# Second operand sum of the middle gate/up pairs moved from an accumulating DMA to the Vector engine, with new per-quad counts and a new semaphore

A Trainium2 kernel in raw Bass, reviewed for correctness before it was run.

## The reference

~~~python
import math
import jax, jax.numpy as jnp
from jax import lax
import numpy as np
D_MODEL = 2048
BATCH = 1
SEQ = 256
DEPTH = 2
N_DIFF_HEADS = 8
DIFF_HEAD_DIM = 64
DIFF_V_DIM = 2 * DIFF_HEAD_DIM
ATTN_WIDTH = N_DIFF_HEADS * DIFF_V_DIM
CONV_WIDTH = D_MODEL - ATTN_WIDTH
CONV_K = 3
IN_PROJ_WIDTH = 3 * ATTN_WIDTH + 3 * CONV_WIDTH
D_FF = -(-8 * D_MODEL // (3 * 256)) * 256
ROPE_THETA = 10000.0
EPS = 1e-6
Q_BLOCK = 128
kernel_name = 'hybrid_diffattn_shortconv_encoder'
def rmsnorm(t, g):
    tf = t.astype(jnp.float32)
    tf = tf * lax.rsqrt(jnp.mean(tf * tf, axis=-1, keepdims=True) + EPS)
    return (tf * g.astype(jnp.float32)).astype(t.dtype)
def rope_tables(seq):
    pos = jnp.arange(seq, dtype=jnp.float32)
    inv_freq = ROPE_THETA ** (-jnp.arange(0, DIFF_HEAD_DIM, 2, dtype=jnp.float32) / DIFF_HEAD_DIM)
    ang = pos[:, None] * inv_freq[None, :]
    return jnp.cos(ang)[:, None, :], jnp.sin(ang)[:, None, :]
def apply_rope(t, cos, sin):
    tf = t.astype(jnp.float32)
    t1, t2 = jnp.split(tf, 2, axis=-1)
    return jnp.concatenate([t1 * cos - t2 * sin, t2 * cos + t1 * sin], axis=-1).astype(t.dtype)
def diff_attention(q, k, v, lam):
    b, s = q.shape[0], q.shape[1]
    nb = s // Q_BLOCK
    scale = DIFF_HEAD_DIM ** -0.5
    qf = (q.astype(jnp.float32) * scale).reshape(b, nb, Q_BLOCK, 2 * N_DIFF_HEADS, DIFF_HEAD_DIM)
    qf = qf.transpose(1, 0, 2, 3, 4)
    kf = k.astype(jnp.float32)
    def one_block(qb):
        sc = jnp.einsum('bqhd,bkhd->bhqk', qb, kf)
        p = jax.nn.softmax(sc, axis=-1).reshape(b, N_DIFF_HEADS, 2, Q_BLOCK, s)
        w = p[:, :, 0] - lam * p[:, :, 1]
        return jnp.einsum('bhqk,bkhe->bqhe', w.astype(v.dtype), v)
    o = lax.map(one_block, qf)
    return o.transpose(1, 0, 2, 3, 4).reshape(b, s, N_DIFF_HEADS, DIFF_V_DIM)
def short_gated_conv(gate_b, gate_c, u, w):
    z = gate_c * u
    zp = jnp.pad(z, ((0, 0), (1, 1), (0, 0)))
    y = zp[:, :-2] * w[0] + zp[:, 1:-1] * w[1] + zp[:, 2:] * w[2]
    return gate_b * y
def setup_inputs(seed: int = 0) -> dict:
    key = jax.random.key(seed)
    ks = jax.random.split(key, 15)
    f32 = jnp.float32
    nrm = lambda k, shape, s: jax.random.normal(k, shape, f32) * s
    return {
        'x': nrm(ks[0], (BATCH, SEQ, D_MODEL), 1.0),
        'norm_mix': 1.0 + nrm(ks[1], (DEPTH, D_MODEL), 0.02),
        'w_in': nrm(ks[2], (DEPTH, D_MODEL, IN_PROJ_WIDTH), D_MODEL ** -0.5),
        'lambda_q1': nrm(ks[3], (DEPTH, DIFF_HEAD_DIM), 0.1),
        'lambda_k1': nrm(ks[4], (DEPTH, DIFF_HEAD_DIM), 0.1),
        'lambda_q2': nrm(ks[5], (DEPTH, DIFF_HEAD_DIM), 0.1),
        'lambda_k2': nrm(ks[6], (DEPTH, DIFF_HEAD_DIM), 0.1),
        'subln': 1.0 + nrm(ks[7], (DEPTH, DIFF_V_DIM), 0.02),
        'conv_w': nrm(ks[8], (DEPTH, CONV_K, CONV_WIDTH), CONV_K ** -0.5),
        'w_out': nrm(ks[9], (DEPTH, D_MODEL, D_MODEL), D_MODEL ** -0.5),
        'norm_ffn': 1.0 + nrm(ks[10], (DEPTH, D_MODEL), 0.02),
        'w_gate': nrm(ks[11], (DEPTH, D_MODEL, D_FF), D_MODEL ** -0.5),
        'w_up': nrm(ks[12], (DEPTH, D_MODEL, D_FF), D_MODEL ** -0.5),
        'w_down': nrm(ks[13], (DEPTH, D_FF, D_MODEL), D_FF ** -0.5),
        'norm_final': 1.0 + nrm(ks[14], (D_MODEL,), 0.02),
    }
def reference(x, norm_mix, w_in, lambda_q1, lambda_k1, lambda_q2, lambda_k2, subln,
              conv_w, w_out, norm_ffn, w_gate, w_up, w_down, norm_final):
    b, s, _ = x.shape
    cos, sin = rope_tables(s)
    splits = [ATTN_WIDTH, 2 * ATTN_WIDTH, 3 * ATTN_WIDTH,
              3 * ATTN_WIDTH + CONV_WIDTH, 3 * ATTN_WIDTH + 2 * CONV_WIDTH]
    for l in range(DEPTH):
        lam_init = 0.8 - 0.6 * math.exp(-0.3 * l)
        h = rmsnorm(x, norm_mix[l])
        proj = h @ w_in[l]
        q, k, v, gate_b, gate_c, u = jnp.split(proj, splits, axis=-1)
        q = apply_rope(q.reshape(b, s, 2 * N_DIFF_HEADS, DIFF_HEAD_DIM), cos, sin)
        k = apply_rope(k.reshape(b, s, 2 * N_DIFF_HEADS, DIFF_HEAD_DIM), cos, sin)
        v = v.reshape(b, s, N_DIFF_HEADS, DIFF_V_DIM)
        lam = (jnp.exp(jnp.sum(lambda_q1[l].astype(jnp.float32) * lambda_k1[l].astype(jnp.float32)))
               - jnp.exp(jnp.sum(lambda_q2[l].astype(jnp.float32) * lambda_k2[l].astype(jnp.float32)))
               + lam_init)
        o_attn = diff_attention(q, k, v, lam)
        o_attn = (rmsnorm(o_attn, subln[l]) * (1.0 - lam_init)).reshape(b, s, ATTN_WIDTH)
        o_conv = short_gated_conv(gate_b, gate_c, u, conv_w[l])
        x = x + jnp.concatenate([o_attn.astype(x.dtype), o_conv.astype(x.dtype)], axis=-1) @ w_out[l]
        h = rmsnorm(x, norm_ffn[l])
        x = x + (jax.nn.silu(h @ w_gate[l]) * (h @ w_up[l])) @ w_down[l]
    return rmsnorm(x, norm_final)
_drawn_inputs = setup_inputs
def setup_inputs(seed=0):
    import zlib
    import numpy as np
    out = dict(_drawn_inputs(seed))
    spreads = {}
    factors = {'subln': 4.078, 'norm_ffn': 3.237, 'norm_final': 2.782}
    for name, (base, spread) in spreads.items():
        noise = np.random.default_rng([zlib.crc32(name.encode()), seed]).standard_normal(out[name].shape)
        drawn = base * np.exp(spread * noise) if base else spread * noise
        out[name] = __import__('jax').numpy.asarray(drawn.astype(out[name].dtype))
    for name, factor in factors.items():
        out[name] = (out[name] * factor).astype(out[name].dtype)
    return out
~~~

## The kernel before

This version passed the check below.

Parts that the change does not touch are left out, as marked.

~~~python
import math
import numpy as np
from concourse import mybir
import concourse.bass as bass
F32 = mybir.dt.float32
F32R = mybir.dt.float32r
BF16 = mybir.dt.bfloat16
ALU = mybir.AluOpType
ACT = mybir.ActivationFunctionType
AX_X = mybir.AxisListType.X
P = 128
S = 256
QT = S // P
DM = 2048
DEPTH = 2
HEADS = 8
HD = 64
AW = HEADS * 2 * HD
CW = DM - AW
FF = -(-8 * DM // (3 * 256)) * 256
EPS = 1e-6
THETA = 10000.0
KT = DM // P
FT = FF // P
CT = CW // P
COLS = 512
BT = COLS // P
NCH = DM // COLS
UNIT_KT = 2
LOAD_KT = 2 * UNIT_KT
NRAW = 4
NRAW_GU = NRAW + 2
SPLIT_TILES = 10
FINAL_UNITS = 3
UNITS = KT // UNIT_KT
DUNITS = FT // UNIT_KT
FIRST_UNITS = 4
NQK = 2 * AW // COLS
NV = AW // COLS
NG = CW // COLS
NGU = 2 * FF // COLS
NORMS = 2 * DEPTH + 1
GU_SEVENS = 5
DOWN_SEVENS = 10
FORM_BATCH = 2
GU_BATCHES = -(-GU_SEVENS // FORM_BATCH)
OUT_BATCHES = GU_BATCHES - 1
GU_FIRST_ORDER = [("left", 4), ("right", 4), ("left", 5), ("first", 0), ("first", 1), ("second", 0), ("first", 2),
                  ("right", 5), ("second", 1), ("first", 3), ("left", 6), ("second", 2), ("right", 6), ("second", 3),
                  ("left", 7), ("right", 7)]
GU_FOUR_ORDER = [("left", 4), ("right", 4), ("first", 0), ("first", 1), ("left", 5), ("second", 0), ("first", 2),
                 ("right", 5), ("second", 1), ("first", 3), ("left", 6), ("second", 2), ("right", 6), ("second", 3),
                 ("left", 7), ("right", 7)]
GU_FIVE_ORDER = [("left", 5), ("right", 5), ("first", 0), ("first", 1), ("left", 6), ("second", 0), ("first", 2),
                 ("right", 6), ("second", 1), ("first", 3), ("second", 2), ("first", 4), ("second", 3), ("second", 4),
                 ("left", 7), ("right", 7)]
GU_FIRST_TILES = [0, 2, 5, 7, 0, 3, 5, 7, 0, 2, 4, 6, 0, 2, 4, 6, 8, 0, 2, 4]
GU_FIVE_TILES = [8, 6, 3, 0, 8, 6, 3, 0, 8, 5, 3, 0, 8, 6, 3, 0, 8, 6, 2, 4, 0]
GU_FOUR_TILES = [7, 2, 4, 7, 0, 2, 4, 6, 0, 2, 4, 6, 0, 2, 4, 6, 8, 0, 2, 4]
GU_FIVES = range(1, NGU // 2 - 2)
GU_FOUR = NGU // 2 - 2
POOL_UNIT = 4
POOL_FIRST = [("right", 7)]
POOL_FIVE = [('left', 5), ('right', 5), ('right', 7)]
POOL_NOT = [('left', p) for p in GU_FIVES if p != GU_FIVES[0]]
SECOND_AHEAD = (1, 2, 3, 4)
AHEAD_ALWAYS = ([("v", 0, 1, 2), ("v", 1, 1, 2), ("gate", 0, 1, 4)]
                + [("gate", i, k, after) for i in range(1, 3 * NG) for k, after in ((1, 2), (1, 3))[:1 + (i in SECOND_AHEAD)]]
                + [("out", 0, 1, 2), ("out", 1, 1, 2), ("out", 2, 1, 2), ("out", 3, 1, 2)])
AHEAD = [AHEAD_ALWAYS, AHEAD_ALWAYS]
PREPARED = [([(p, 4) for p in GU_FIVES] + [(p, 0) for p in GU_FIVES])[:len(ahead)] for ahead in AHEAD]
AHEAD = [ahead[:len(prepared)] for ahead, prepared in zip(AHEAD, PREPARED)]
PREPARED = [sorted(prepared) for prepared in PREPARED]
GU_LAST_ORDER = [("left", 2), ("left", 3), ("right", 2), ("right", 3), ("first", 0), ("left", 4), ("right", 4),
                 ("second", 0), ("first", 1), ("left", 5), ("right", 5), ("second", 1),
                 ("left", 6), ("left", 7), ("right", 6), ("right", 7)]
DOWN_BATCHES = DOWN_SEVENS // FORM_BATCH
FIRST_BATCHES = DOWN_BATCHES - 1
PLAIN_TAIL = (DUNITS - 2, DUNITS - 1)
DOWN_TURNS = [
# ... lines 81 to 85 left out
LAST_TURNS = [((), (10,)), ((0,), (11,)), ((1,), (12,)), ((2,), (13,)), ((3,), (14,)), ((4, 5), (15,)),
              ((6, 7), (16,)), ((8, 9), (17,)), ((), (18,)), ((), (19,) + PLAIN_TAIL)]
FORM_TURN = 4
# ... lines 89 to 98 left out
OUT_ORDER = [0, 1, 2, 3, 4, 5, 8, 9, 10, 11, 6, 7, 12, 13, 14, 15]
C_MIX = 0
C_FFN = C_MIX + DEPTH * KT
C_CONV = C_FFN + DEPTH * KT
C_SUB = C_CONV + DEPTH * 3 * CT
N_CONST = C_SUB + DEPTH
class Load:
    def __init__(self, plan, place, half, whole=True):
        self.place, self.half = place, half
        prior = plan.at_place[place]
        self.before = [prior[h] for h in ((0, 1) if whole else (half,)) if prior[h] is not None]
        if whole and half == 1:
            self.before = []
# ... lines 112 to 154 left out
FOLD_STEPS = {"gu": 3, "down": 6}
FORM_STEPS = 4
class Pair:
    def __init__(self, plan, i, blocks, order, turns=None):
        self.name, self.i, self.blocks, self.order, self.turns = blocks[0].name, i, blocks, order, turns
        self.layer = blocks[0].layer
        self.number, self.fold0 = plan.pair_count, plan.fold_steps
        plan.pair_count += 1
        plan.fold_steps += FOLD_STEPS[self.name]
        for name, tiles in ((GU_FIRST_ORDER, GU_FIRST_TILES), (GU_FIVE_ORDER, GU_FIVE_TILES), (GU_FOUR_ORDER, GU_FOUR_TILES)):
            if order is name:
                plan.given = list(tiles)
        self.quads = {}
        self.first, self.fours = order is GU_FIRST_ORDER, order in (GU_FIRST_ORDER, GU_FOUR_ORDER)
        self.five = order is GU_FIVE_ORDER
        self.quad_loads = {}
        if self.fours:
            self.load_four(plan)
        for part, k in order:
            if part == "first":
                q = self.quads[k] = Quad(self, k)
                q.prepared = self.name == "gu" and (i, k) in PREPARED[self.layer]
                q.loads = self.quad_loads[k] if self.fours else plan.next_place()
                if not q.prepared:
                    q.number = plan.quads
                    plan.quads += 1
                    plan.places[q.raw()] += 1
                    q.added = plan.places[q.raw()]
                q.joint = self.five or self.fours
                q.split = [plan.split_unit(q.loads, t) for t in ((3,) if q.joint else (2, 1))]
            elif part == "second":
                q = self.quads[k]
                q.sum_loads = plan.next_place() if q.prepared else q.loads
                q.split += [plan.split_unit(q.sum_loads, 2), plan.split_unit(q.sum_loads, 2)]
            else:
                plan.unit(blocks[part == "right"], k, by_pool=self.five and (part, k) in POOL_FIVE and (part, i) not in POOL_NOT or self.first and (part, k) in POOL_FIRST
                          or self.fours and not self.first and k == POOL_UNIT)
        self.sums_taken = plan.taken[max(q.split[-1] for q in self.quads.values())][1]
    def load_four(self, plan):
        def place_of_units(k, place):
            for half, block in enumerate(self.blocks):
                block.load[k] = Load(plan, place, half)
        def place_of_quad(k, place):
            self.quad_loads[k] = [Load(plan, place, 0), Load(plan, place, 1)]
        if self.first:
            a, d, b, c = plan.rotation
        else:
            a, b, c, d = plan.rotation
        place_of_units(4, a)
        place_of_quad(0, b)
        place_of_quad(1, c)
        place_of_units(5, d)
        place_of_quad(2, a)
        self.blocks[0].load[6] = Load(plan, d, 0, whole=False)
        place_of_quad(3, b)
        self.blocks[1].load[6] = Load(plan, d, 1, whole=False)
        place_of_units(7, c)
        plan.rotation = [a, d, b, c]
class Plan:
    def __init__(self):
        self.tiles = self.lows = self.units_taken = self.quads = self.pair_count = self.fold_steps = 0
        self.ready_at = []
        self.by_dve = self.by_pool = 0
        self.stores = [0] * NRAW
        self.taken = []
        self.span, self.after = [], []
        self.next_tile, self.given, self.tile_held = 0, [], [-1] * SPLIT_TILES
        self.rotation, self.half_load = list(range(NRAW)), None
        self.at_place = [[None, None] for _ in range(NRAW_GU)]
        self.places = [0] * NRAW_GU
        self.emptied = []
        self.blocks = []
        self.by = {}
        self.pairs = {}
        for layer in range(DEPTH):
            for name, n, by_tokens, units in (("qk", NQK, False, UNITS), ("v", NV, True, UNITS),
                                              ("gate", 3 * NG, False, UNITS), ("out", NCH, True, UNITS),
                                              ("gu", NGU, True, UNITS), ("down", NCH, True, DUNITS)):
                made = []
                for i in range(n):
                    b = Block(self, layer, name, i, by_tokens, units)
                    self.by[layer, name, i] = b
                    made.append(b)
                    if name not in ("gu", "down"):
                        self.blocks.append(b)
                        for k in range(units):
                            self.unit(b, k)
                            for number, place in enumerate(AHEAD[layer]):
                                if place[:3] == (name, i, k):
                                    b.ahead.setdefault(k, []).append(Ahead(self, layer, number))
                    elif i % 2:
                        if name == "gu":
                            if i // 2 == GU_FIVES[0]:
                                self.rotation = list(range(NRAW, NRAW_GU)) + self.rotation
                            elif i // 2 == GU_FOUR:
                                self.emptied.append([[load.last for load in self.at_place[place]]
                                                     for place in range(NRAW, NRAW_GU)])
                                self.rotation = [place for place in self.rotation if place < NRAW]
                            pair = Pair(self, i // 2, made[-2:], GU_FIVE_ORDER if i // 2 in GU_FIVES
# ... lines 254 to 291 left out
    def unit(self, block, k, by_pool=False):
        if block.first_unit is None:
            block.first_unit = k
        if k not in block.load:
            if self.half_load is None:
                block.load[k], self.half_load = self.next_place()
# ... lines 298 to 300 left out
def build_program(nc, x, x_t_d, w_in, w_out, w_gu, w_down, consts_d, lambdas_d, tables_d, ident_d, gain_d, out):
# ... lines 302 to 318 left out
    resid = put("resid", [P, QT, DM], F32)
    raw_gu = at("raw_gu", [P, NRAW_GU - NRAW, LOAD_KT, COLS], F32, resid_at)
    sums_kept = nc.dram_tensor("sums_kept", (DEPTH, max(map(len, PREPARED)), P, LOAD_KT, COLS), F32, kind="Internal").ap()
    resid_kept = nc.dram_tensor("resid_kept", (DEPTH, P, QT, DM), F32, kind="Internal").ap()
# ... lines 323 to 379 left out
    FORM = 16 * P
    FORMS = {"gu": 4, "down": 3}
    DOWN_FORM = FORMS["down"] * 4 * P * FORM_BATCH
    form_at = {"down": [(xg_at + 2 * DOWN_FORM * b, xg_at + DOWN_FORM * (2 * b + 1), FORM_BATCH)
                        for b in range(DOWN_BATCHES)],
               "gu": [(shared_end - 4 * FORM * (b + 1), shared_end - 4 * FORM * b - 2 * FORM, min(FORM_BATCH, GU_SEVENS - FORM_BATCH * b))
                      for b in range(GU_BATCHES)]}
    form_hi, form_lo, form_sum = ({n: [at(f"form_{part}_{n}{b}", [P, quads, FORMS[n], P], kind, places[place])
                                       for b, (*places, quads) in enumerate(form_at[n])] for n in form_at}
                                  for part, kind, place in (("hi", F32R, 0), ("lo", F32R, 1), ("sum", F32, 1)))
    gate_up = at("gate_up", [P, FT, COLS], F32, shared)
    final_gain = at("final_gain", [P, DM], F32, xg_at)
    bank = [nc.alloc_psum_tensor(f"bank{i}", [P, COLS], F32) for i in range(8)]
    SCORE = [bank[4], bank[5]]
    TURN = bank[6]
    MIX = bank[7]
    XT = [bank[4 + i] for i in range(BT)]
    SUM_A, SUM_AH, SUM_BHA, SUM_BH = bank[4], bank[5], bank[6], bank[7]
    F_E, F_S3, F_S2, F_S4 = range(4)
    GATE_UP = {(0, 0): 0, (0, 1): 1, (1, 0): 3, (1, 1): 2}
    RMS = bank[6]
    sem = nc.alloc_semaphore
    raw_landed = [[sem(f"raw_landed{i}_{half}") for half in range(2)] for i in range(NRAW_GU)]
    first_half_landed = [sem(f"first_half_landed{k}") for k in range(FIRST_UNITS)]
    x_t_landed = [sem(f"x_t_landed{k}") for k in range(UNITS)]
# ... lines 405 to 417 left out
    scores_done = sem("scores_done")
    turned = sem("turned")
    heads_mixed = sem("heads_mixed")
    heads_turned = sem("heads_turned")
    hi_ready = sem("hi_ready")
    first_half_hi = sem("first_half_hi")
    low_copied = sem("low_copied")
    xg_hi = sem("xg_hi")
    squared = sem("squared")
    lam_exped = sem("lam_exped")
    silu_done = sem("silu_done")
    hidden_turned = sem("hidden_turned")
    hidden_hi = sem("hidden_hi")
    conv_mid = sem("conv_mid")
    conv_hi = sem("conv_hi")
    probs_done = sem("probs_done")
    wt_copied = sem("wt_copied")
    o_squared = sem("o_squared")
    o_hi = sem("o_hi")
    out_ready_2 = sem("out_ready_2")
    form_his = sem("form_his")
    h_landed = [sem(f"h_landed{i}") for i in range(NRAW_GU)]
    b_added = [sem(f"b_added{i}") for i in range(NRAW_GU)]
    sum_step = sem("sum_step")
    sums_made = sem("sums_made")
    sums_stored = [sem(f"sums_stored{i}") for i in range(NRAW)]
    resid_out = sem("resid_out")
    resid_back = sem("resid_back")
    sum_copied = sem("sum_copied")
    weights_ready = sem("weights_ready")
    pool_weights_ready = sem("pool_weights_ready")
    first_half_ready = sem("first_half_ready")
    bank_free = sem("bank_free")
    set_up = sem("set_up")
    warm_set = sem("warm_set")
    lam_step = sem("lam_step")
    xg_ready = sem("xg_ready")
    ms_step = sem("ms_step")
    ms_ready = sem("ms_ready")
    rms_copied = sem("rms_copied")
    tables_ready = sem("tables_ready")
    rope_step = sem("rope_step")
    rope_done = sem("rope_done")
    gate_stored = sem("gate_stored")
    z_ready = sem("z_ready")
    conv_step = sem("conv_step")
    conv_ready = sem("conv_ready")
# ... lines 465 to 483 left out
    lo_bits = lambda ap: ap.bitcast(F32)
    def raw_place(place):
        return raw[:, place] if place < NRAW else raw_gu[:, place - NRAW]
    def fourth_form(part, b):
# ... lines 488 to 508 left out
    with nc.Block() as block:
        @block.sync
        def _(sp):
# ... lines 512 to 522 left out
            def place_free(loading):
                for kind in ("dve", "pool"):
                    numbers = [prior.last[kind] for prior in loading.before if kind in prior.last]
                    if numbers:
                        wait_for_split(sp, max(numbers))
                for early in {prior.ahead for prior in loading.before if prior.ahead is not None}:
                    sp.wait_ge(sums_stored[early.place], early.stored)
            def load_ahead(early):
# ... lines 531 to 541 left out
            def load_sums(quad):
                number = PREPARED[quad.pair.layer].index((quad.pair.i, quad.k))
                for half, loading in enumerate(quad.sum_loads):
                    place_free(loading)
                    tiles = slice(UNIT_KT * half, UNIT_KT * (half + 1))
                    sp.dma_start(raw_place(quad.sums())[:, tiles, :], sums_kept[quad.pair.layer, number, :, tiles, :]
                                 ).then_inc(raw_landed[quad.sums()][half], 16)
            def load(blk, k):
# ... lines 550 to 554 left out
                t = OUT_ORDER[t] if blk.name == "out" else t
                sp.dma_start(raw_place(place)[:, UNIT_KT * half:UNIT_KT * (half + 1), :],
                             src[blk.layer, first + blk.i, :, t:t + UNIT_KT, :]).then_inc(raw_landed[place][half], 16)
            def load_quad(quad):
                left, right = quad.pair.blocks
                weights, place, t = sources[left.name][0], quad.raw(), UNIT_KT * quad.k
                for loading in quad.loads:
                    place_free(loading)
                if not quad.prepared:
                    sp.dma_start(raw_place(place)[:, 3, :], weights[right.layer, right.i, :, t + 1, :]
                                 ).then_inc(h_landed[place], 16)
                sp.dma_start(raw_place(place)[:, 0:UNIT_KT, :], weights[left.layer, left.i, :, t:t + UNIT_KT, :]
                             ).then_inc(raw_landed[place][0], 16)
                sp.dma_start(raw_place(place)[:, 2, :], weights[right.layer, right.i, :, t, :]
                             ).then_inc(raw_landed[place][1], 16)
            def load_pair(pair):
                for part, k in pair.order:
                    if part == "first":
                        load_quad(pair.quads[k])
                    elif part == "second":
                        if pair.quads[k].prepared:
                            load_sums(pair.quads[k])
                    else:
                        load(pair.blocks[part == "right"], k)
            def load_four(pair):
# ... lines 580 to 586 left out
                load_quad(pair.quads[1])
                if not pair.first:
                    load(left, 5)
                    load(right, 5)
# ... lines 591 to 608 left out
            for blk in plan.blocks[2:]:
                if isinstance(blk, Pair) and blk.name == "gu" and blk.i == GU_FIVES[0]:
                    sp.wait_ge(resid_out, 16 * (blk.layer + 1))
                if isinstance(blk, Pair) and blk.name == "gu" and blk.i == NGU // 2 - 1:
                    for place in range(NRAW, NRAW_GU):
                        for half in range(2):
                            for n in plan.emptied[blk.layer][place - NRAW][half].values():
# ... lines 616 to 628 left out
        def _(pool):
# ... lines 630 to 637 left out
                for r in range(4):
                    pool.dma_start(swaps[c % 2][32 * r:32 * r + 32],
                                   qk[32 * (r ^ 1):32 * (r ^ 1) + 32, c * BT:(c + 1) * BT, :]
                                   ).then_inc(swap_landed[c % 2], 16)
            def stage(layer, h):
                q, k = qk[:, h, :], qk[:, h + HEADS, :]
                n = layer * HEADS + h
                scale = q_scale[:].to_broadcast([P, S])
                pool.tensor_tensor(q_scaled[:], q, scale, ALU.mult).then_inc(stage_step, 1)
                pool.tensor_tensor(q_hi[:], q, scale, ALU.mult).then_inc(stage_step, 1)
                pool.tensor_copy(k_hi[:], k).then_inc(stage_step, 1)
                pool.wait_ge(stage_step, 3 * n + 3)
                pool.tensor_tensor(q_lo[:], q_scaled[:], lo_bits(q_hi[:]), ALU.subtract)
                pool.tensor_tensor(k_lo[:], k, lo_bits(k_hi[:]), ALU.subtract).then_inc(staged, 1)
            def head_rms(layer, h):
                n = layer * HEADS + h
                pool.wait_ge(o_ms_ready, n + 1)
                pool.tensor_tensor(o_rms[:], o_ms[:], neg_half[:], ALU.pow).then_inc(o_rms_ready, 1)
            def gate(layer, u):
                for j in range(BT):
                    pool.wait_ge(conv_step, layer * (2 * CT) + (2 * BT * u + BT + j + 1))
                    pool.tensor_tensor(ev[:, j, :], ev[:, j, :], gates[:, BT * u + j, :], ALU.mult).then_inc(gated, 1)
            def add_b(quad):
                if quad.prepared:
                    return
                right = quad.pair.blocks[1]
                weights = w_gu if quad.pair.name == "gu" else w_down
                pool.wait_ge(h_landed[quad.raw()], 16 * quad.added)
                pool.dma_start(raw_place(quad.raw())[:, 3, :], weights[right.layer, right.i, :, UNIT_KT * quad.k, :],
                               accum_op=ALU.add).then_inc(b_added[quad.raw()], 16)
            def split(blk, k):
                slot, half = blk.raw(k)
                pool.wait_ge(hi_ready, blk.split[k] + 1)
                tiles = plan.span[blk.split[k]]
                pool.tensor_tensor(wlo[:, tiles], raw_place(slot)[:, half * UNIT_KT:(half + 1) * UNIT_KT, :],
                                   lo_bits(whi[:, tiles]), ALU.subtract).then_inc(pool_weights_ready, 1)
            def split_first_units(prior, pair):
                pool.wait_ge(sum_copied, prior.number + 1)
                for blk in pair.blocks:
                    split(blk, POOL_UNIT)
            pool.wait_ge(set_up, 2)
            for layer in range(DEPTH):
                if layer > 0:
                    rms(2 * layer)
                else:
                    rms(0)
                for c in range(NQK):
                    swap(layer, c)
                pool.wait_ge(rope_done, layer * NQK + NQK)
                stage(layer, 0)
                pool.wait_ge(scores_done, layer * HEADS + 1)
# ... lines 689 to 709 left out
                for p in GU_FIVES:
# ... lines 711 to 719 left out
                    add_b(later.quads[0])
                    if later.five:
                        add_b(later.quads[1])
                        wait_for_split(pool, later.blocks[0].split[5])
# ... lines 724 to 741 left out
        def _(act):
            def split_free(n):
                if plan.after[n] is not None:
                    kind, count = plan.taken[plan.after[n]]
                    act.wait_ge(tile_done if kind == "tile" else unit_taken, count)
            def split(blk, first, last):
                for k in range(first, last):
# ... lines 749 to 751 left out
                    act.activation(whi[:, plan.span[blk.split[k]]],
                                   raw_place(slot)[:, half * UNIT_KT:(half + 1) * UNIT_KT, :], ACT.Copy).then_inc(hi_ready, 1)
                    for early in sum(blk.ahead.values(), []):
                        if AHEAD[early.layer][early.number][3] == k:
                            keep_sums(early)
            def keep_sums(early):
                act.wait_ge(sums_made, early.count)
                act.dma_start(sums_kept[early.layer, early.number], raw[:, early.place]
                              ).then_inc(sums_stored[early.place], 16)
            def split_quad(quad, n, tiles):
                split_free(quad.split[n])
                place = quad.sums() if n < 0 else quad.raw()
                act.activation(whi[:, plan.span[quad.split[n]]], raw_place(place)[:, tiles, :], ACT.Copy
                               ).then_inc(hi_ready, 1)
            def first_parts(quad):
                act.wait_ge(raw_landed[quad.raw()][0], quad.landed())
                if quad.joint:
                    act.wait_ge(raw_landed[quad.raw()][1], quad.landed())
                    split_quad(quad, 0, slice(0, 3))
                else:
                    split_quad(quad, 0, slice(0, 2))
                    act.wait_ge(raw_landed[quad.raw()][1], quad.landed())
                    split_quad(quad, 1, slice(2, 3))
            def second_parts(quad):
                if quad.prepared:
                    for half, loading in enumerate(quad.sum_loads):
                        act.wait_ge(raw_landed[quad.sums()][half], loading.landed)
                else:
                    act.wait_ge(b_added[quad.raw()], 16 * quad.added)
                    act.wait_ge(second_sums, quad.number + 1)
                split_quad(quad, -2, slice(2, 4))
                split_quad(quad, -1, slice(0, 2))
            def turn(pair, n):
                numbers, ks = pair.turns[n]
                left, right = pair.blocks
                quads = [pair.quads[k] for k in numbers]
                if len(quads) == 2:
                    first_parts(quads[0])
                    first_parts(quads[1])
                    split(left, ks[0], ks[0] + 1)
                    second_parts(quads[0])
                    split(right, ks[0], ks[0] + 1)
                    second_parts(quads[1])
                    return
                elif len(quads) == 1:
                    first_parts(quads[0])
                    split(left, ks[0], ks[0] + 1)
                    split(right, ks[0], ks[0] + 1)
                else:
                    split(left, ks[0], ks[-1] + 1)
                    split(right, ks[0], ks[-1] + 1)
                for quad in quads:
# ... lines 804 to 817 left out
            def low_halves(blk, ev_free=None):
                if ev_free is not None:
                    act.wait_ge(ev_free[0], ev_free[1])
                for j in range(BT):
# ... lines 822 to 1164 left out
        def _(dve):
            def sum_ahead(early, step):
# ... lines 1167 to 1169 left out
                if step == 0:
                    for half, loading in enumerate(early.loads):
                        dve.wait_ge(raw_landed[early.place][half], loading.landed)
                    dve.tensor_tensor(bh, bh, b, ALU.add).then_inc(sum_step, 1)
                elif step == 1:
                    dve.tensor_tensor(a, a, bh, ALU.subtract).then_inc(sum_step, 1)
                else:
                    a_bh = raw[:, early.place, 1:2, :]
                    dve.tensor_tensor(o_and_b, o_and_b, a_bh.to_broadcast([P, 2, COLS]), ALU.add).then_inc(sums_made, 1)
            def sums_ahead(blk, k, steps, n=0):
                if n < len(blk.ahead.get(k, [])):
                    for step in steps:
                        sum_ahead(blk.ahead[k][n], step)
            def split(blk, first, last):
                for k in range(first, last):
                    slot, half = blk.raw(k)
                    dve.wait_ge(hi_ready, blk.split[k] + 1)
                    tiles = plan.span[blk.split[k]]
                    dve.tensor_tensor(wlo[:, tiles], raw_place(slot)[:, half * UNIT_KT:(half + 1) * UNIT_KT, :],
                                      lo_bits(whi[:, tiles]), ALU.subtract).then_inc(weights_ready, 1)
            def split_quad(quad, n, tiles):
                into = plan.span[quad.split[n]]
                dve.wait_ge(hi_ready, quad.split[n] + 1)
                place = quad.sums() if n < 0 else quad.raw()
                dve.tensor_tensor(wlo[:, into], raw_place(place)[:, tiles, :], lo_bits(whi[:, into]), ALU.subtract
                                  ).then_inc(weights_ready, 1)
            def first_sum(quad):
                a, bh = (raw_place(quad.raw())[:, i, :] for i in (1, 3))
                wait_for_split(dve, quad.split[0])
                dve.wait_ge(b_added[quad.raw()], 16 * quad.added)
                dve.tensor_tensor(a, a, bh, ALU.subtract).then_inc(first_sums, 1)
            def other_sums(quad):
                o_and_b, a_bh = raw_place(quad.raw())[:, 0:3:2, :], raw_place(quad.raw())[:, 1:2, :]
                wait_for_split(dve, quad.split[-3])
                dve.wait_ge(first_sums, quad.number + 1)
                dve.tensor_tensor(o_and_b, o_and_b, a_bh.to_broadcast([P, 2, COLS]), ALU.add).then_inc(second_sums, 1)
            def first_parts(quad):
                if quad.joint:
                    split_quad(quad, 0, slice(0, 3))
                else:
                    split_quad(quad, 0, slice(0, 2))
                    split_quad(quad, 1, slice(2, 3))
            def second_parts(quad):
                split_quad(quad, -2, slice(2, 4))
                split_quad(quad, -1, slice(0, 2))
            def turn(pair, n):
                numbers, ks = pair.turns[n]
                left, right = pair.blocks
                quads = [pair.quads[k] for k in numbers]
                if len(quads) == 2:
                    first_parts(quads[0])
                    first_sum(quads[0])
                    first_parts(quads[1])
# ... lines 1223 to 1241 left out
            def form_sums(layer, name, b=0):
# ... lines 1243 to 1248 left out
                if name == "down" and b == 0:
                    dve.wait_ge(hidden_turned, (layer + 1) * NGU)
                    dve.wait_ge(tile_done, at_block[layer, "down", 0].tile0)
                dve.tensor_tensor(both, lo_bits(source[:, tiles, 0:S]), lo_bits(source[:, tiles, S:2 * S]), ALU.add
                                  ).then_inc(form_step, 1)
                tok = both.rearrange("p (k u) (h s) -> p k (u h) s", u=UNIT_KT, h=QT)
# ... lines 1255 to 1257 left out
                dve.wait_ge(form_step, n + 2)
                dve.tensor_tensor(sums[:, :, F_S2], sums[:, :, F_E], tok[:, :, 2], ALU.add).then_inc(form_step, 1)
                dve.wait_ge(form_step, n + 3)
                last = fourth_sum if name == "down" else sums[:, :, F_S4]
# ... lines 1262 to 1268 left out
            def gu_fold(pair):
# ... lines 1270 to 1275 left out
                dve.tensor_tensor(gate_up[:, t + 2:t + 4, :], SUM_AH[:].unsqueeze(1).to_broadcast([P, 2, COLS]),
                                  gate_up[:, t + 1:t + 4:2, :], ALU.add).then_inc(fold_step, 1)
            def gates_ups(pair, right, q):
                blk = pair.blocks[right]
# ... lines 1280 to 1282 left out
                dve.wait_ge(tile_done, blk.tile0 + q + 1)
                dve.tensor_tensor(tile, bank[blk.bank(q)][:], tile, ALU.add
                                  ).then_inc(bank_free, 1)
            def gu_tail(pair):
# ... lines 1287 to 1306 left out
            def gu_rest(pair):
# ... lines 1308 to 1313 left out
                split(right, 5, 6)
                second_parts(q1)
                first_sum(q2)
                if pair.first:
                    form_sums(pair.layer, "gu", GU_BATCHES - 1)
                first_parts(q3)
                other_sums(q2)
                split(left, 6, 7)
                second_parts(q2)
                first_sum(q3)
                split(right, 6, 7)
                other_sums(q3)
                if pair.first:
                    form_low(pair.layer, "gu", GU_BATCHES - 1)
                second_parts(q3)
                split(left, 7, 8)
                if not pair.first:
                    split(right, 7, 8)
                gu_fold(pair)
                gates_ups(pair, 0, 0)
            def sums_of(quad):
                if quad.prepared:
                    return
                first_sum(quad)
                other_sums(quad)
            def second_part(quad):
                split_quad(quad, -2, slice(2, 4))
            def gu_five(pair, prior, later):
                q = [pair.quads[k] for k in range(GU_SEVENS)]
                layer, before = prior.layer, [b.i for b in prior.blocks]
                gates_ups(prior, 0, 1)
                gates_ups(prior, 1, 0)
                gates_ups(prior, 1, 1)
                hidden_products(layer, before[0], 0)
                hidden_products(layer, before[0], 1)
                first_parts(q[0])
                hidden_products(layer, before[1], 0)
                hidden_products(layer, before[1], 1)
                hidden_low(layer, before[0])
                first_parts(q[1])
                hidden_low(layer, before[1])
                split(pair.blocks[0], 6, 7)
                sums_of(q[0])
                second_parts(q[0])
                sums_of(q[1])
                first_parts(q[2])
                split(pair.blocks[1], 6, 7)
# ... lines 1361 to 1369 left out
                split(pair.blocks[0], 7, 8)
                if later.five:
                    split(later.blocks[0], 5, 6)
                gu_fold(pair)
# ... lines 1374 to 1410 left out
            def fold(pair):
# ... lines 1412 to 1415 left out
                dve.wait_ge(resid_back, 16 * (pair.layer + 1))
                dve.tensor_tensor(resid[:, 0, left], SUM_A[:], resid[:, 0, left], ALU.add).then_inc(fold_step, 1)
                dve.tensor_tensor(two[:, 0], two[:, 0], SUM_BHA[:], ALU.subtract).then_inc(fold_step, 1)
                dve.wait_ge(fold_step, n + 2)
                dve.tensor_tensor(two[:, 1], two[:, 0], SUM_BH[:], ALU.subtract).then_inc(fold_step, 1)
                dve.wait_ge(fold_step, n + 3)
                dve.tensor_tensor(resid[:, 1, left], resid[:, 1, left], two[:, 1], ALU.add).then_inc(fold_step, 1)
                dve.wait_ge(fold_step, n + 4)
                dve.tensor_tensor(two, SUM_AH[:].unsqueeze(1).to_broadcast([P, 2, COLS]), two, ALU.add
                                  ).then_inc(fold_step, 1)
                dve.wait_ge(fold_step, n + 5)
                dve.tensor_tensor(resid[:, :, right], resid[:, :, right], two, ALU.add).then_inc(fold_step, 1)
            def sums(blk, qk_block=None, between=None):
                for j in range(BT):
                    if j == BT // 2 and between is not None:
                        sums_ahead(between, 1, range(3), 1)
                    dst = ev[:, j, :] if qk_block is None else qk[:, qk_block * BT + j, :]
                    dve.wait_ge(low_copied, blk.low0 + j + 1)
                    dve.tensor_tensor(dst, bank[blk.bank(j)][:, 0:S], ev[:, j, :], ALU.add).then_inc(bank_free, 1)
            def rotate(layer, c):
                n = layer * NQK + c
# ... lines 1437 to 1442 left out
                dve.wait_ge(rope_step, n * 2 + 2)
                dve.tensor_tensor(tiles, tiles, other[:], ALU.add).then_inc(rope_done, 1)
            def add_residual(blk, pair=None):
                if pair is not None:
                    dve.wait_ge(fold_step, pair.fold0 + FOLD_STEPS["down"])
                for q in range(QT):
                    at_c = resid[:, q, cols_of(blk.i)]
                    dve.wait_ge(tile_done, blk.tile0 + q + 1)
                    dve.tensor_tensor(at_c, bank[blk.bank(q)][:], at_c, ALU.add).then_inc(bank_free, 1)
            def first_low_parts(k):
                for t in range(UNIT_KT * k, UNIT_KT * (k + 1)):
# ... lines 1454 to 1472 left out
            def norm_sums(norm):
                dve.wait_ge(squared, (norm + 1) * QT * NCH)
                dve.reduce_sum(mean_sq[:], sq_sum[:], AX_X).then_inc(ms_step, 1)
                dve.wait_ge(ms_step, norm + 1)
                dve.tensor_scalar(mean_sq[:], mean_sq[:], 1.0 / DM, EPS, ALU.mult, ALU.add).then_inc(ms_ready, 1)
            def norm_spread(layer):
                dve.wait_ge(rms_spread, layer + 1)
# ... lines 1480 to 1504 left out
            def conv_neighbours(layer, u):
                for side in range(2):
                    for j in range(BT):
# ... lines 1508 to 1512 left out
                        else:
                            dve.wait_ge(conv_step, layer * (2 * CT) + (2 * BT * u + j + 1))
                            to, frm = ev[:, j, 0:S - 1], gates[:, t, 1:S]
                        dve.scalar_tensor_tensor(to, frm, consts[:, c:c + 1], to, ALU.mult, ALU.add
                                                 ).then_inc(conv_step, 1)
            def conv_low(layer, u, first=0, last=BT):
# ... lines 1519 to 1528 left out
            def combine(layer, h):
# ... lines 1530 to 1538 left out
                for q in range(QT):
                    dve.wait_ge(w_step, step + (3 + q))
                    dve.scalar_tensor_tensor(probs[:, 0, q, :], probs[:, 1, q, :], exp_inv[:, QT + q:QT + q + 1],
                                             probs[:, 0, q, :], ALU.mult, ALU.add).then_inc(w_step, 1)
            def head_scale(layer, h):
                dve.wait_ge(o_rms_ready, layer * HEADS + (h + 1))
# ... lines 1545 to 1795 left out
            for q in range(QT):
                dve.wait_ge(tile_done, blk.tile0 + q + 1)
                dve.tensor_tensor(resid[:, q, at_c], bank[blk.bank(q)][:], resid[:, q, at_c], ALU.add
                                  ).then_inc(bank_free, 1)
                dve.wait_ge(squared, 2 * DEPTH * QT * NCH + QT * (NCH - 1) + q + 1)
                dve.reduce_sum(mean_sq[:, q:q + 1], sq_sum[:, q, :], AX_X).then_inc(ms_step, 1)
                dve.wait_ge(ms_step, 2 * DEPTH + q + 1)
                dve.tensor_scalar(mean_sq[:, q:q + 1], mean_sq[:, q:q + 1], 1.0 / DM, EPS, ALU.mult, ALU.add
                                  ).then_inc(ms_ready, 1)
                dve.tensor_tensor(resid[:, q, at_c], resid[:, q, at_c], final_gain[:, at_c], ALU.mult
# ... lines 1806 to 2219 left out
def kernel(x, norm_mix, w_in, lambda_q1, lambda_k1, lambda_q2, lambda_k2, subln, conv_w, w_out, norm_ffn,
# ... lines 2221 to 2249 left out
    args = [nc.dram_tensor(f"{n}_dram", a.shape, mybir.dt.from_np(a.dtype), kind="ExternalInput").ap()
            for n, a in ins.items()]
    out = nc.dram_tensor("out_dram", (1, S, DM), F32, kind="ExternalOutput").ap()
# ... lines 2253 to 2256 left out
~~~

## The change

Each unprepared quad needs the sum of two right-hand weight tiles in slot 3 of its raw place. Until now GpSimd made it with an accumulating DMA that fetched the tile in slot 2 from DRAM a second time. For the five-quad gate/up pairs the Vector engine now adds slot 2 into slot 3 directly, which saves that DRAM traffic. The other pairs keep the DMA, so `landed_h`, `added_at` and `vector_adds` give each path its own count, and `b_by_vector` orders the new addition before the subtraction that uses it.

~~~diff
--- before.py
+++ after.py
@@ -178,9 +178,16 @@
                 if not q.prepared:
                     q.number = plan.quads
                     plan.quads += 1
                     plan.places[q.raw()] += 1
-                    q.added = plan.places[q.raw()]
+                    q.landed_h = plan.places[q.raw()]
+                    q.by_vector = self.five
+                    if q.by_vector:
+                        plan.vector_adds += 1
+                        q.added = plan.vector_adds
+                    else:
+                        plan.added_at[q.raw()] += 1
+                        q.added = plan.added_at[q.raw()]
                 q.joint = self.five or self.fours
                 q.split = [plan.split_unit(q.loads, t) for t in ((3,) if q.joint else (2, 1))]
             elif part == "second":
                 q = self.quads[k]
@@ -221,8 +228,9 @@
         self.next_tile, self.given, self.tile_held = 0, [], [-1] * SPLIT_TILES
         self.rotation, self.half_load = list(range(NRAW)), None
         self.at_place = [[None, None] for _ in range(NRAW_GU)]
         self.places = [0] * NRAW_GU
+        self.added_at, self.vector_adds = [0] * NRAW_GU, 0
         self.emptied = []
         self.blocks = []
         self.by = {}
         self.pairs = {}
@@ -437,8 +445,9 @@
     out_ready_2 = sem("out_ready_2")
     form_his = sem("form_his")
     h_landed = [sem(f"h_landed{i}") for i in range(NRAW_GU)]
     b_added = [sem(f"b_added{i}") for i in range(NRAW_GU)]
+    b_by_vector = sem("b_by_vector")
     sum_step = sem("sum_step")
     sums_made = sem("sums_made")
     sums_stored = [sem(f"sums_stored{i}") for i in range(NRAW)]
     resid_out = sem("resid_out")
@@ -657,13 +666,13 @@
                 for j in range(BT):
                     pool.wait_ge(conv_step, layer * (2 * CT) + (2 * BT * u + BT + j + 1))
                     pool.tensor_tensor(ev[:, j, :], ev[:, j, :], gates[:, BT * u + j, :], ALU.mult).then_inc(gated, 1)
             def add_b(quad):
-                if quad.prepared:
+                if quad.prepared or quad.by_vector:
                     return
                 right = quad.pair.blocks[1]
                 weights = w_gu if quad.pair.name == "gu" else w_down
-                pool.wait_ge(h_landed[quad.raw()], 16 * quad.added)
+                pool.wait_ge(h_landed[quad.raw()], 16 * quad.landed_h)
                 pool.dma_start(raw_place(quad.raw())[:, 3, :], weights[right.layer, right.i, :, UNIT_KT * quad.k, :],
                                accum_op=ALU.add).then_inc(b_added[quad.raw()], 16)
             def split(blk, k):
                 slot, half = blk.raw(k)
@@ -776,9 +785,10 @@
                 if quad.prepared:
                     for half, loading in enumerate(quad.sum_loads):
                         act.wait_ge(raw_landed[quad.sums()][half], loading.landed)
                 else:
-                    act.wait_ge(b_added[quad.raw()], 16 * quad.added)
+                    if not quad.by_vector:
+                        act.wait_ge(b_added[quad.raw()], 16 * quad.added)
                     act.wait_ge(second_sums, quad.number + 1)
                 split_quad(quad, -2, slice(2, 4))
                 split_quad(quad, -1, slice(0, 2))
             def turn(pair, n):
@@ -1195,9 +1205,12 @@
                                   ).then_inc(weights_ready, 1)
             def first_sum(quad):
                 a, bh = (raw_place(quad.raw())[:, i, :] for i in (1, 3))
                 wait_for_split(dve, quad.split[0])
-                dve.wait_ge(b_added[quad.raw()], 16 * quad.added)
+                if quad.by_vector:
+                    dve.wait_ge(b_by_vector, quad.added)
+                else:
+                    dve.wait_ge(b_added[quad.raw()], 16 * quad.added)
                 dve.tensor_tensor(a, a, bh, ALU.subtract).then_inc(first_sums, 1)
             def other_sums(quad):
                 o_and_b, a_bh = raw_place(quad.raw())[:, 0:3:2, :], raw_place(quad.raw())[:, 1:2, :]
                 wait_for_split(dve, quad.split[-3])
@@ -1333,8 +1346,11 @@
                 gates_ups(pair, 0, 0)
             def sums_of(quad):
                 if quad.prepared:
                     return
+                b, h = (raw_place(quad.raw())[:, i, :] for i in (2, 3))
+                dve.wait_ge(h_landed[quad.raw()], 16 * quad.landed_h)
+                dve.tensor_tensor(h, h, b, ALU.add).then_inc(b_by_vector, 1)
                 first_sum(quad)
                 other_sums(quad)
             def second_part(quad):
                 split_quad(quad, -2, slice(2, 4))
~~~

## The check

The check is the build for the chip, then a run in the instruction-level simulator with its race detector on. The run must end, and the outputs must be finite and agree with the reference within bounds. The ways it can end:

A. it passes
B. a data race: two accesses to the same memory (SBUF, PSUM or DRAM) that nothing orders, a PSUM bank conflict among them
C. a semaphore race: a wait that different increments can meet, or an increment or clear that is not ordered with a wait and can change what the wait sees
D. deadlock or hang: instructions wait on each other for ever, whether the build finds the cycle, the simulator stops, or the run times out
E. NaN or inf turns up in an output or on the way
F. wrong values: finite, but they differ from the reference by more than the check allows
G. a read of memory that was never written or still holds another tile's data, or an access out of bounds
H. the build refuses the kernel: no space, an operand or instruction that the hardware rules do not allow, or a check of the builder such as low-precision accumulation
I. the chip stops the program with an error

## The review, before the run

**Same operand.** `load_quad` puts right tile `t` in slot 2 and right tile `t + 1` in slot 3, with `t = UNIT_KT * quad.k`. The removed DMA added `weights[right.layer, right.i, :, UNIT_KT * quad.k, :]`, which is slot 2's content. Slot 2 is first modified in `other_sums`, after the new add. Both forms are one fp32 addition, so the values agree.

**Landing of slot 3.** SP increments `h_landed[place]` by 16 per unprepared quad. `landed_h` takes the old `plan.places` count, which still covers every such quad. The Vector engine waits for `16 * quad.landed_h`, the full count for that load.

**Landing of slot 2.** `sums_of` does not wait on `raw_landed[..][1]` itself. Five pairs are `joint`, so ACT's `first_parts` waits on both halves before its Copy. The Vector engine's own `first_parts` then waits `hi_ready >= quad.split[0] + 1`. For q0 and q1 this visibly precedes `sums_of`. For later quads, `wait_for_split(dve, quad.split[0])` in `first_sum` already required that order before the change.

**Vector read after write.** The Trainium skill's "VectorE: DVE Perf Modes" says program order alone does not make a same-engine read-after-write safe. The add increments `b_by_vector`, and `first_sum` waits for it. `first_sums` then guards `other_sums`.

**ACT without `b_added`.** ACT still waits `second_sums >= quad.number + 1`. That increment follows `first_sums`, which follows `b_by_vector`, so slot 3 is complete before `split_quad(quad, -2, slice(2, 4))`.

**Counts.** `NGU` is 22, so `GU_FIVES` is 1 to 8. `AHEAD_ALWAYS` has 3 + 9 + 4 = 16 entries, so quads 0 and 4 of all eight fives are prepared. Quads 1, 2 and 3 remain: 24 additions per layer, 48 in all. `vector_adds` grows in plan order, the order that `quad.number` already imposes on `first_sums`. Prepared quads return before reading `by_vector` or `added`.

**The DMA path.** First, four, last and down pairs number their DMAs with `added_at[place]`. Skipped five quads neither increment nor wait on `b_added`. GpSimd's next `h_landed` wait uses the total including fives, so it cannot pass on an older load.

**Reuse of a place.** SP's `place_free` waits for the prior occupant's splits. The quad's second splits follow ACT's wait on `second_sums`, hence the new add. Successive `h_landed` increments therefore stay ordered with the Vector wait. The same chain covers `raw_gu`, which lies over `resid`, and the `plan.emptied` waits.

**Deadlock.** SP issues slot 3's DMA before the other loads of the same quad, and that DMA needs nothing from the Vector engine beyond `place_free`. GpSimd only loses waits. Its unit splits still wait on `hi_ready`, behind ACT's `split_free`.

**Build.** One more semaphore and one in-place fp32 `tensor_tensor` on SBUF starting in one quadrant. `five` is set before the loop that reads it, and the new Plan counters exist before any Pair is made.

**Least trust.** `sums_of` now adds unconditionally once `prepared` is false, while `add_b` tests `by_vector`. A call for a four or first quad from an omitted line would add twice, race with the DMA and push `b_by_vector` ahead. Conversely, a direct `first_sum` on a five quad would wait for an increment that never comes. `gu_rest`, shared by first and four pairs, calls `first_sum` and `other_sums` directly. `sums_of`, with its `prepared` exit, is visibly used only in `gu_five`, whose pairs alone hold prepared quads. That makes both failures unlikely, though omitted lines keep them from being fully excluded.

Chances: A 84%, B 5%, C 2%, D 4%, E 0.5%, F 3%, G 0.5%, H 1%, I 0%.
Forecast: A

## The result

The version passed the check. It also gave the right result on a Trainium2 chip.

## Which parts matter

Each of these was run through the same check:

- the change without its part at lines 665 to 665 (from `pool.wait_ge(h_landed[quad.raw()], 16 * quad.added)`) of the kernel before: failed with a data race ("RaceCondition: Single-core race (core 0) / WRITE(raw_49) without proper synchronization with prior op READ(raw_49) which is Pool instruction #99, but this WRITE is only synchronized with Pool instructions through #98. The current op is SDMA packets on SWDGE queue 0 (qPoolDynamic) engines 0,1,2,3,4,5,6,7,8,9,10,11,12,13,14,15 (#20 on engine 0). / Prior Instruction I-1830 :  PL TensorTensor wait:S[hi_ready]>=295 out=[dt.float32r@wlo_51_set:[[5120, 128], [1, 1024]]] in=[dt.float32@raw_49_set+3072:[[8192, 128], [1, 1024]], dt.float32@whi_50_set:[[5120, 128],")
- the change without its part at lines 780 to 780 (from `act.wait_ge(b_added[quad.raw()], 16 * quad.added)`) of the kernel before: deadlocked ("DeadlockException: Deadlock detected! / simulate(): machine quiescent with 32 timeline(s) still parked — deadlock: /   core 0 I-13601: parked on DeviceAcquire { device: Engine { engine: PE, component: WAIT_STAGE }, role: OTHER, parts: DeviceParts { mask: 65535, mode: 0 } }")
- the change without its part at lines 1199 to 1337 (from `dve.wait_ge(b_added[quad.raw()], 16 * quad.added)`) of the kernel before: deadlocked ("DeadlockException: Deadlock detected! / simulate(): machine quiescent with 41 timeline(s) still parked — deadlock: /   core 0 I-13447: parked on DeviceAcquire { device: Engine { engine: PE, component: WAIT_STAGE }, role: OTHER, parts: DeviceParts { mask: 65535, mode: 0 } }")

## Why

The change splits one count into three. For an unprepared quad, `landed_h` counts the slot 3 loads at its place. `added` counts either the accumulating DMAs at that place or the Vector additions. The version holds because every wait uses the count that belongs to its semaphore. Each of the three runs with a part left out pairs a wait with a count that does not belong to its semaphore; the third also lacks the addition.

**The GpSimd wait on the load.** SP increments `h_landed[place]` for every unprepared quad, five pairs included, while `added_at[place]` skips the five pairs. In layer 0 the two counts agree until the first five pair and differ afterwards wherever a five quad used the place. With `16 * quad.added` kept in `add_b`, a later wait can be met by an older load.

That run failed with a data race. The prior operation is a Pool `TensorTensor` reading `raw_49_set+3072`, 1024 elements per partition. A place holds 4 × 512 = 2048 elements, so this is slots 2 and 3 of place 1. The instruction has the shape of Pool's `split` of a right-hand unit. The accumulating DMA was ordered only through Pool instruction #98, and that read is #99.

With `16 * quad.landed_h`, the DMA waits for the new load. SP issues that load after `place_free`, which waits for the prior splits of kind `"pool"`. That chain orders the write after the read.

**ACT's wait.** A five quad's `added` is now its place in one global run of Vector additions. `add_b` returns early for it, so `b_added` does not move. Kept unconditional, `act.wait_ge(b_added[quad.raw()], 16 * quad.added)` asks for 48 at the third unprepared quad of the first five pair.

Before that only the first pair has made DMA additions. `load_four` gives its four quads places b, c, a, b, so no place exceeds 32. The places from `NRAW` up have none. ACT would stall there at the latest, and the run deadlocked. The printed line names a parked PE instruction, not ACT, so the stall point is read from the code.

In the final version the `if not quad.by_vector` skips this wait. ACT relies on `second_sums`, which follows `first_sums`, which follows `b_by_vector`.

**The Vector side.** Leaving out both the branch in `first_sum` and the addition in `sums_of` makes the Vector engine wait on `b_added` for the same unreachable count. That run deadlocked too. With the part in place, `b_by_vector` rises by one per addition. `sums_of` makes the addition immediately before `first_sum` waits for it, so the wait can be met.

**The data.** Slot 2 holds tile `t` and slot 3 holds tile `t + 1`. The addition therefore forms the sum the DMA formed by fetching tile `t` again. `first_parts` reads only slots 0 to 2 (`slice(0, 3)`), so an in-place write to slot 3 does not disturb it. `other_sums` changes slot 2 only after waiting for `first_sums`.

**Not settled.** These were not run: the addition without its `h_landed` wait; `first_sum` with no wait on `b_by_vector`; and `sums_of` placed before `first_parts`. The landing of slot 2 rests on the order of calls in `gu_five`, part of which lies in omitted lines. The full version's pass shows the detector found no fault in that order.

## On a chip

The result states that this version also gave the right values on a Trainium2 chip, so correctness is not left open for that run. The same-engine hazard a chip could have exposed, a Vector result read by the next Vector instruction, is described in the Trainium skill's "VectorE: DVE Perf Modes", and `b_by_vector` covers it. Whether the change is faster is shown by nothing here.

## The review in hindsight

The forecast of a pass was right. Two steps decided it, and the runs bear both out.

The first is "GpSimd's next `h_landed` wait uses the total including fives, so it cannot pass on an older load." The run that kept `16 * quad.added` there gave a data race.

The second is "Skipped five quads neither increment nor wait on `b_added`", together with the chain through `second_sums` for ACT. Keeping ACT's wait, or leaving out the Vector part, deadlocked.

One weakness is real but small. The review did not set the DMA count at a place against the Vector count in numbers. It could have noted that the first pair puts at most two DMA additions on any place, while the Vector count reaches three within the first five pair.

Its place of least trust was a call of `sums_of` for a pair that uses the DMA, or a direct `first_sum` on a five quad. The full version's pass speaks against both; no run provokes either. The shown failures came from pairing a semaphore with the wrong count.

## What to carry to other kernels

When some producers of a counted event move to another engine, give each semaphore its own count and check every wait against the increments that still reach it. A count that is now too small can let a wait pass on an older load; in the first run this showed as a data race. A wait left on the old producer's semaphore with a count that its increments no longer reach showed as a deadlock in the other two. When a result moves onto the Vector engine and the next Vector instruction reads it, program order alone does not make that read safe, as the Trainium skill's "VectorE: DVE Perf Modes" explains; here a semaphore stands between the two.
